# A change to a kernel

A Trainium2 kernel in raw Bass. Each change is traced through the code before it is run; then its result is given, and at the end why.

## The inputs

From the reference program:

~~~python
D_MODEL = 2048
BATCH = 1
SEQ = 256
DEPTH = 1
CHUNK = 64
Q_BLOCK = 128
HEAD_DIM = 128
D_MIX = D_MODEL
D_SB = D_MIX // 2
D_CH = D_MIX - D_SB
N_HEADS_SB = D_SB // HEAD_DIM
N_HEADS_CH = D_CH // HEAD_DIM
LEFT_CHUNKS = 8
BAND = LEFT_CHUNKS + 1
REL_CLIP = 256
N_REL = REL_CLIP + CHUNK
D_IN = 4 * D_SB + 4 * D_CH
NORM_EPS = 1e-6
NEG_BIG = -1e30
MLA_NOPE = 128
MLA_ROPE = 64
MLA_V = 128
MLA_HEADS = D_MODEL // MLA_V
MLA_Q_RANK = 768
MLA_KV_RANK = 512
MLA_QK = MLA_NOPE + MLA_ROPE
ROPE_THETA = 10000.0
SWA_HEAD_DIM = 64
SWA_HEADS = D_MODEL // SWA_HEAD_DIM
SWA_KV_HEADS = 4
SWA_GROUP = SWA_HEADS // SWA_KV_HEADS
WINDOW = 128
BLOCK = 128
REL_BUCKETS = 32
REL_MAX_DIST = 128
D_FF = 5632
CONV_WIDTH = 3
EPS = 1e-6
NEG = -1e30
MLA_IN = MLA_Q_RANK + MLA_KV_RANK + MLA_ROPE
SWA_Q = SWA_HEADS * SWA_HEAD_DIM
SWA_KV = SWA_KV_HEADS * SWA_HEAD_DIM
N_BRANCH = 2
IN_COLS = MLA_IN + SWA_Q + 2 * SWA_KV + N_BRANCH * D_MODEL
_drawn_inputs = setup_inputs
def setup_inputs(seed=0):
    out = dict(first_inputs(seed))
    for name, value in second_inputs(seed + 1).items():
        if name != "x":
            out[name + "_2"] = value
    return out
def setup_inputs(seed=0):
    import zlib
    import numpy as np
    out = dict(_drawn_inputs(seed))
    spreads = {}
    factors = {'norm_g': 6.122,
     'q_norm_g': 8.0,
     'k_norm_g': 8.0,
     'rel_bias': 8.0,
     'g_q_lat_2': 50.392,
     'g_kv_lat_2': 23.096,
     'sinks_2': 56.128,
     'conv_b_2': 200.0,
     'c_2': 3.509,
     'w_ada_2': 3.298,
     'b_ada_2': 8.0,
     'g_pre_mix_2': 8.0,
     'g_post_mix_2': 8.0,
     'w_in_2': 4.818,
     'w_uq_2': 5.144,
     'w_ukv_2': 4.839,
     'rel_bias_2': 44.38,
     'w_o_2': 4.82,
     'g_pre_ffn_2': 8.0,
     'g_post_ffn_2': 8.0,
     'w_up_2': 4.689,
     'conv_w_2': 4.679,
     'w_down_2': 4.686}
    for name, (base, spread) in spreads.items():
        noise = np.random.default_rng([zlib.crc32(name.encode()), seed]).standard_normal(out[name].shape)
        drawn = base * np.exp(spread * noise) if base else spread * noise
        out[name] = __import__('jax').numpy.asarray(drawn.astype(out[name].dtype))
    for name, factor in factors.items():
        out[name] = (out[name] * factor).astype(out[name].dtype)
    return out
~~~

## The kernel

This version passes the check below. Parts that the changes do not touch are left out, as marked.

~~~python
from contextlib import ExitStack, contextmanager
import numpy as np
import concourse.bass as bass
from concourse import mybir
F32 = mybir.dt.float32
F32R = mybir.dt.float32r
BF16 = mybir.dt.bfloat16
ALU = mybir.AluOpType
ACT = mybir.ActivationFunctionType
AX = mybir.AxisListType
ds = bass.ds
P = 128
SEQ = 256
ST = SEQ // P
D = 2048
KT = D // P
PANEL = 512
SLOTS = KT // 2
AHEAD = 3
RING = 4
EPS = 1e-6
NEG = -1e30
HD = 128
N_A = N_B = 8
CHUNK = 64
REL_CLIP = 256
N_REL = REL_CLIP + CHUNK
MLA_H, ROPE, Q_RANK, KV_RANK = 16, 64, 768, 512
# ... lines 29 to 32 left out
FF = 5632
FT = FF // P
# ... lines 35 to 37 left out
C_ADA, C_CONVB, C_CONVW = 128, 256, 384
PARAM_ROWS = [108, 96, FT * 2, FT * 2, FT * 2, FT * 2]
SH1, SC1, GT1, SH2, SC2, GT2 = range(6)
class Tally:
    def __init__(self, eng, credits):
        self.eng, self.credits = eng, credits
# ... lines 44 to 47 left out
        if self.i is not None and key in self.stride:
# ... lines 49 to 52 left out
    def ready(self, sem, k=1):
        return self._next(("ready", sem.name), k) + self.credits.get(sem.name, 0)
    def free(self, sem, k=1):
        return self._next(("free", sem.name), k)
    def skip(self, sem, k=1, what="ready"):
        self._next((what, sem.name), k)
    @contextmanager
    def loop(self, n, **strides):
        keys = {}
        for name, k in strides.items():
            what, sem = name.split("_", 1)
            keys[(what, sem)] = k
        before = dict(self.count)
        with self.eng.Fori(0, n) as i:
            self.i, self.stride = i, keys
            yield i
            self.i = None
        for key in {*self.count, *keys}:
            moved = self.count.get(key, 0) - before.get(key, 0)
            if moved != keys.get(key, 0):
                raise ValueError(f"{key}: moved {moved}, stride {keys.get(key, 0)}")
            self.count[key] = before.get(key, 0) + n * moved
def block_kernel(nc, x, norm_g, w_in, q_norm_g, k_norm_g, rel_bias, w_out, c_2, w_ada_2, b_ada_2,
# ... lines 76 to 79 left out
    with ctx:
# ... lines 81 to 83 left out
        credits = {"chunk_used": RING, "acc_free0": 1, "acc_free1": 1,
# ... lines 85 to 89 left out
        def sem(name):
            s = ctx.enter_context(nc.semaphore(name))
            semaphores[name] = s
            return s
        raw = sb("raw", [P, RING, 1024])
        w_hi = sb("w_hi", [P, RING, 1024], F32R)
        w_lo = sb("w_lo", [P, RING, 1024], F32R)
        aT_hi = sb("aT_hi", [P, KT, SEQ], F32R)
        aT_lo = sb("aT_lo", [P, KT, SEQ], F32R)
# ... lines 99 to 101 left out
        arena = sb("arena", [P, 19584])
        def rows(at, width):
            return arena[:, at:at + ST * width].rearrange("p (s n) -> p s n", s=ST)
        X = rows(0, D)
        QKV_B = rows(0, 3 * N_B * HD)
        QKV_A = rows(6144, 3 * N_A * HD)
        ADA_1 = arena[:, 12288:12288 + 2 * D]
        ADA_SC2 = arena[:, 16384:16384 + D]
        PARAM = arena[:, 16384:16384 + 768].rearrange("p (t n) -> p t n", t=6)
        Q = rows(0, MLA_H * (HD + ROPE))
        KV = rows(6144, MLA_H * 2 * HD)
        LATR = rows(6144, LAT)
        QS = rows(14336, SWA_H * SWA_D)
        KVS = rows(18432, 2 * SWA_G * SWA_D)
        KR = rows(19456, ROPE)
        MIX = rows(4096, D)
        G_MIX = arena[:, 8192:8192 + D]
# ... lines 119 to 124 stand in the diff
        ADA_GT2 = arena[:, 17408:17408 + D]
        stage = sb("stage", [P, ST, 2, HD])
        qkT = sb("qkT", [P, 2 * SEQ])
        s_sb = sb("s_sb", [P, 2, 384])
        pT = sb("pT", [P, 2, 384])
        bias = sb("bias", [P, 1024])
# ... lines 131 to 145 left out
        stat = sb("stat", [P, 16])
# ... lines 147 to 152 left out
        squares = sb("squares", [P, 4 * ST])
# ... lines 154 to 156 left out
        PS = ctx.enter_context(nc.psum_tensor("PS", [P, 8, 512], F32))
        B_T, B_S0, B_S1, B_P, B_O = 2, 3, 4, 5, 7
        B_G = 6
        B_UP1 = 4
# ... lines 161 to 164 left out
        conv_g = [s_sb[:, 0, 0:SEQ], pT[:, 0, 0:SEQ]]
        conv_u = [s_sb[:, 1, 0:SEQ], pT[:, 1, 0:SEQ]]
# ... lines 167 to 170 left out
        landed = [sem(f"landed{i}") for i in range(RING)]
        hi_ready, lo_ready = sem("hi_ready"), sem("lo_ready")
        chunk_used = sem("chunk_used")
# ... lines 174 to 178 left out
        ada_done = sem("ada_done")
# ... lines 180 to 183 left out
        stored = sem("stored")
# ... lines 185 to 189 left out
        var_ready, std_ready = sem("var_ready"), sem("std_ready")
# ... lines 191 to 201 left out
        sb_w_done, sb_o_ready, sb_o_done = sem("sb_w_done"), sem("sb_o_ready"), sem("sb_o_done")
        ada_cols, mod_ready = sem("ada_cols"), sem("mod_ready")
        win_cols, win_ready, win_stored = sem("win_cols"), sem("win_ready"), sem("win_stored")
        x_saved = sem("x_saved")
        kr_staged, kr_T, kr_ready = sem("kr_staged"), sem("kr_T"), sem("kr_ready")
        acc_zeroed, row_landed, ffn_row_landed = sem("acc_zeroed"), sem("row_landed"), sem("ffn_row_landed")
# ... lines 208 to 215 stand in the diff
        block = ctx.enter_context(nc.Block())
        PE_PANEL = dict(ready_lo_ready=8, free_acc_free0=1, free_acc_free1=1)
        LANDED = {f"ready_landed{r}": 16 for r in range(RING)}
        ACT_PANEL = dict(**{k: 2 * v for k, v in LANDED.items()}, free_chunk_used=8)
        DVE_PANEL = dict(ready_hi_ready=8)
        START_B = (1, 3)
        COLUMNS = ((0, 1), (2, 3), (4,), (5,), (6,), (7,), (), ())
        def due(slot, after, start, before):
            j, odd = divmod(slot - after, 2)
            who = start if j >= 0 else before
            return None if odd or who is None else (*who, j % 4)
        N_PANELS = 16 + 4 + 3 + 1 + 6 + 8 + 4 + 4 + 4 + 4
        @block.sync
        def _(sp):
            T = Tally(sp, credits)
            n_raw, n_ada, n_bias = [0], [0], [0]
            def load(src, first=False):
                m = n_raw[0]
                n_raw[0] += 1
                if not first:
                    sp.wait_ge(lo_ready, T.ready(lo_ready))
# ... lines 237 to 239 left out
                sp.dma_start(dst, src).then_inc(landed[m % RING], 16)
            def load_chunk(w, j, c0, first=False):
                load(w[2 * P * j:2 * P * (j + 1), ds(c0, PANEL)].rearrange("(k p) n -> p k n", p=P), first)
            def load_ada(row, c0):
                j = n_ada[0] % 2
                n_ada[0] += 1
                sp.wait_ge(ada_done, T.free(ada_done))
                sp.dma_start(ada_raw[:, j, :], w_ada_2[0, ds(row, P), c0:c0 + 1024]).then_inc(ada_landed[j], 16)
# ... lines 248 to 266 left out
            for s in range(ST):
                sp.dma_start(X[:, s, :], x[0, s * P:(s + 1) * P, :]).then_inc(x_landed, 16)
            for j in range(2):
                load_chunk(W_IN, j, 4 * N_A * HD, first=True)
            for t, r, src, n in [(0, C_NORM, norm_g, KT), (0, C_PREMIX, g_pre_mix_2, KT),
# ... lines 272 to 275 left out
                sp.dma_start(PARAM[r:r + n, t, :], src.rearrange("a (r n) -> (a r) n", n=P)).then_inc(par_landed, 16)
            sp.dma_start(PARAM[0:2 * FT, 3:6, :], conv_w_2[0].rearrange("t (r n) -> r t n", n=P)).then_inc(par_landed, 16)
# ... lines 278 to 280 left out
            sp.dma_start(sink[:], bass.AP(sinks_2.tensor, 0, [[0, P], [1, SWA_H]])).then_inc(misc_landed, 16)
            sp.dma_start(hot, bucket_hot).then_inc(misc_landed, 16)
            sp.wait_ge(const_ready, 1)
            sp.dma_start(table[0:BUCKETS, :], rel_bias_2).then_inc(misc_landed, 16)
# ... lines 285 to 289 left out
            def chunk_bias(h):
                b = n_bias[0] % 2
                n_bias[0] += 1
                sp.wait_ge(bias_used, T.free(bias_used))
                for q0 in (0, CHUNK):
                    first, end = 2 * P * b + CHUNK - q0, 2 * P * (b + 1)
                    src = bass.AP(rel_bias.tensor, h * N_REL, [[1, CHUNK], [1, end - first]])
                    sp.dma_start(bias[q0:q0 + CHUNK, first:end], src).then_inc(bias_landed[b], 16)
# ... lines 298 to 334 left out
            def window_bias(i, slot):
# ... lines 336 to 340 left out
                sp.wait_ge(bias_used, T.free(bias_used))
# ... lines 342 to 344 left out
            sp.wait_ge(win_stored, 16)
            sp.wait_ge(s_read, T.ready(s_read, N_B + MLA_H))
# ... lines 347 to 352 left out
            def load_down(kt, half):
                load(w_down_2[0, ds(kt * P, P), 1024 * half:1024 * (half + 1)])
            panels(4, W_O, 0, lambda j: load_up(j, 0), ada_piece(SH2, 8), free_ada_done=4)
            def up_panel(p, kt=None, last=False):
                for slot in range(SLOTS):
                    if slot + RING < SLOTS:
                        load_up(slot + RING, p * 256)
                    elif last:
                        load_down(slot // 2 - 2, slot % 2)
                    else:
                        load_up(slot + RING - SLOTS, p * 256 + 256)
                    if kt is not None and slot in (1, 5):
                        load_ada(kt * P, GT2 * D + 1024 * (slot // 4))
            up_panel(0)
            with T.loop(KT, ready_lo_ready=8, free_ada_done=2) as i:
                up_panel(i + 1, i)
            with T.loop(4, ready_lo_ready=8) as i:
                up_panel(i + (KT + 1))
            up_panel(21, last=True)
            with T.loop(FT // 2 - 1, ready_lo_ready=4) as i:
# ... lines 373 to 386 stand in the diff
            def select(dst, keep_if, base, channel, step, fill):
                return nc.gpsimd.affine_select(out=dst, in_=dst, compare_op=keep_if, fill=fill, base=base,
                                               pattern=[[step, dst.shape[1]]], channel_multiplier=channel)
            for k, (dst, v) in enumerate(((ident, 0.0), (ident_b, 0.0), (tri, -1.0), (below, 1.0), (neg_b, NEG),
                                          (ones, 1.0), (minus1, -1.0), (zero_c, 0.0))):
                nc.gpsimd.memset(dst[:], v).then_inc(pool_step, 1)
# ... lines 393 to 407 left out
            def stage_sb(h):
                pool.wait_ge(sb_transposed, T.free(sb_transposed))
# ... lines 410 to 412 left out
            pool.wait_ge(acc_free[1], credits["acc_free1"] + 9)
            pool.wait_ge(qk_transposed, credits["qk_transposed"] + N_B)
# ... lines 415 to 418 left out
            for s in range(ST):
                nc.gpsimd.dma_start(X[:, s, :], x[0, s * P:(s + 1) * P, :]).then_inc(x_again, 16)
            pool.wait_ge(s_read, credits["s_read"] + N_B)
# ... lines 422 to 425 left out
            def rope(dst, src, done):
                half = ROPE // 2
                nc.gpsimd.tensor_tensor(tmp_r[:, :, 0:half], src[:, :, half:ROPE], sinT[:, :, 0:half], ALU.mult)
                nc.gpsimd.tensor_tensor(tmp_r[:, :, half:ROPE], src[:, :, 0:half], sinT[:, :, half:ROPE], ALU.mult)
                nc.gpsimd.tensor_tensor(dst, src, cosT, ALU.mult).then_inc(pool_step, 1)
                pool.wait_ge(pool_step, T.ready(pool_step))
                nc.gpsimd.tensor_tensor(dst, dst, tmp_r, ALU.add).then_inc(done, 1)
# ... lines 433 to 438 left out
            for s in range(ST):
                nc.gpsimd.dma_start(x1_dram[s * P:(s + 1) * P, :], X[:, s, :]).then_inc(x_saved, 16)
            pool.wait_ge(rope_landed, 32)
            pool.wait_ge(acc_free[1], credits["acc_free1"] + 16 + 4 + 3)
            rope(stage_r, KR[:], kr_staged)
            pool.wait_ge(kr_T, 1)
            def stage_mla(h):
                pool.wait_ge(qk_transposed, T.free(qk_transposed))
# ... lines 447 to 449 left out
            pool.wait_ge(acc_free[1], credits["acc_free1"] + 16 + 4 + 4 + 6 + 1)
# ... lines 451 to 454 left out
            pool.wait_ge(o_ready, credits["o_ready"] + N_B + MLA_H // 2)
            nc.gpsimd.memset(ADA_GT1, 0.0).then_inc(acc_zeroed, 1)
            def stage_swa(group, j):
                pool.wait_ge(qk_transposed, T.free(qk_transposed))
# ... lines 459 to 464 left out
            pool.wait_ge(acc_free[1], credits["acc_free1"] + 16 + 4 + 4 + 6 + 8 + 1)
# ... lines 466 to 468 left out
            pool.wait_ge(o_ready, credits["o_ready"] + N_B + MLA_H)
# ... lines 470 to 472 left out
            pool.wait_ge(gates_used, credits["gates_used"] + 4 + 4 + 4)
            nc.gpsimd.dma_start(B_MIX, bass.AP(b_ada_2.tensor, GT1 * D, [[0, P], [1, D]])).then_inc(row_landed, 16)
            for s in range(ST):
                nc.gpsimd.dma_start(X[:, s, :], x1_dram[s * P:(s + 1) * P, :]).then_inc(x_again, 16)
            pool.wait_ge(rows_T, 8 + 8 + 8 + 5 + 8)
            nc.gpsimd.memset(ADA_GT2, 0.0).then_inc(acc_zeroed, 1)
            pool.wait_ge(acc_zeroed, 6)
# ... lines 480 to 490 stand in the diff
            n = [0]
            def split():
                m = n[0]
                n[0] += 1
                act.wait_ge(landed[m % RING], T.ready(landed[m % RING], 16))
                act.wait_ge(chunk_used, T.free(chunk_used))
                nc.scalar.activation(w_hi[:, m % RING, :], raw[:, m % RING, :], ACT.Copy).then_inc(hi_ready, 1)
            give(act, "qkT_full", "pT_full", "sb_qkT", "sb_w_done")
            nc.scalar.preload_act_table_set("natural_log_exp_and_others")
            def square(src, total):
                width = src.shape[-1]
                dst = full[:, 0:width] if width <= PANEL else \
                    PS[:, B_T:B_T + 4, :].rearrange("p b n -> p (b n)")[:, 0:width]
                nc.scalar.activation(dst, src, ACT.Square, accum_out=total).then_inc(act_step, 1)
                act.wait_ge(act_step, T.ready(act_step))
            def root(at, n=ST):
                act.wait_ge(std_ready, T.ready(std_ready))
                r = stat[:, 8 + at:8 + at + n]
                nc.scalar.activation(r, stat[:, at:at + n], ACT.Ln).then_inc(act_step, 1)
                act.wait_ge(act_step, T.ready(act_step))
                nc.scalar.activation(r, r, ACT.Exp, scale=-0.5).then_inc(var_ready, 1)
            def columns_hi(j, dst, gain=None, shift=None, banks=B_T):
                act.wait_ge(rows_T, T.ready(rows_T))
                bank = PS[:, banks + j % 4, :]
# ... lines 515 to 527 left out
            def after_T(kind, j=0):
                act.wait_ge(qk_transposed, T.ready(qk_transposed))
                act.wait_ge(scores_done, T.free(scores_done))
# ... lines 531 to 539 left out
            def after_S(kind, i=None, j=None):
                act.wait_ge(nm_full, T.ready(nm_full))
                act.wait_ge(p_transposed, T.free(p_transposed))
# ... lines 543 to 545 left out
                for e in range(n):
# ... lines 547 to 549 left out
                    for t, (a, b) in enumerate(((0, P), (P, 384))):
                        last = nc.scalar.activation(s_sb[:, e, a:b], s_sb[:, e, a:b], ACT.Exp,
                                                    bias=smx[:, 4 + n * t + e:5 + n * t + e],
                                                    accum_out=smx[:, 8 + n * t + e:9 + n * t + e])
                last.then_inc(p_done, 1)
            def after_P(kind):
                act.wait_ge(p_transposed, T.ready(p_transposed))
                act.wait_ge(o_ready, T.free(o_ready))
# ... lines 558 to 560 left out
            def squares_b(p):
                for s in range(ST):
                    act.wait_ge(acc_free[s], T.ready(acc_free[s]))
                    for j in range(PANEL // HD):
                        nc.scalar.activation(full[:, 0:HD], QKV_B[:, s, ds(p * PANEL + j * HD, HD)], ACT.Square,
                                             accum_out=mean_b[:, s, ds(p * (PANEL // HD) + j, 1)]).then_inc(act_step, 1)
                        act.wait_ge(act_step, T.ready(act_step))
            def sb_T():
                act.wait_ge(sb_transposed, T.ready(sb_transposed))
                act.wait_ge(sb_zdone, T.free(sb_zdone))
# ... lines 571 to 684 left out
            act.nop().then_inc(var_ready, 1)
# ... lines 686 to 701 left out
            for slot in range(SLOTS):
                split()
                if slot == 0:
# ... lines 705 to 708 left out
                    act.nop().then_inc(var_ready, 1)
# ... lines 710 to 715 left out
            nc.scalar.activation(krT, PS[0:ROPE, B_O, 0:SEQ], ACT.Copy).then_inc(kr_ready, 1)
            act.wait_ge(x_saved, 32)
            for c in range(3):
                for _ in range(QT):
                    split()
                for half in range(2):
                    for s in range(ST):
                        products(s if half else 0, QT)
                        nc.scalar.activation(Q[:, s, 1024 * c + PANEL * half:1024 * c + PANEL * (half + 1)],
                                             PS[:, 2 * half + s, :], ACT.Copy).then_inc(acc_free[s], 1)
# ... lines 726 to 744 left out
            def mix_squares(p):
                for s in range(ST):
                    products(s)
                    square(PS[:, s, :], squares[:, ds(p + 4 * s, 1)])
                    act.nop().then_inc(gate_ready, 1)
            first_panel(aT_hi)
            nc.scalar.preload_act_table_set("natural_log_exp_and_others")
            mix_squares(0)
            with T.loop(3, **GATED, ready_act_step=2) as i:
                for slot in range(SLOTS):
                    split()
                mix_squares(i + 1)
            act.nop().then_inc(var_ready, 1)
            root(0)
            for j in range(2 * ST):
                s, half = j // 2, j % 2
                act.wait_ge(x2_ready, j + 1)
                square(X[:, s, 1024 * half:1024 * (half + 1)], squares[:, 2 * s + half:2 * s + half + 1])
# ... lines 763 to 773 stand in the diff
                last.then_inc(conv_a, 1)
# ... lines 775 to 816 stand in the diff
            T = Tally(dve, credits)
            n = [0]
            def split():
                m = n[0]
                n[0] += 1
                dve.wait_ge(hi_ready, T.ready(hi_ready))
                nc.vector.tensor_tensor(w_lo[:, m % RING, :], raw[:, m % RING, :], w_hi[:, m % RING, :].bitcast(F32),
                                        ALU.subtract).then_inc(lo_ready, 1)
            def link(ins):
                ins.then_inc(dve_step, 1)
                dve.wait_ge(dve_step, T.ready(dve_step))
            give(dve, "acc_free0", "acc_free1", "ada_done", "s_read", "o_done", "bias_used", "conv_d", "y_done", "gates_used",
                 "sb_o_done")
            def products(s, chunks=SLOTS):
                if s == 0:
                    dve.wait_ge(acc_ready, T.ready(acc_ready))
                else:
                    dve.wait_ge(chunk_used, T.ready(chunk_used, chunks))
# ... lines 835 to 853 left out
            def ada(acc, half, kt):
# ... lines 855 to 858 left out
                dve.wait_ge(ada_done, T.ready(ada_done, 0))
                nc.vector.scalar_tensor_tensor(out=part, in0=ada_raw[:, j, :], scalar=silu_c[:, ds(kt, 1)],
                                               in1=part, op0=ALU.mult, op1=ALU.add).then_inc(ada_done, 1)
                T.skip(ada_done)
            n_ada = [0]
            def mod_columns(parts, more=False):
                dve.wait_ge(ada_cols, T.ready(ada_cols))
                for j, part in enumerate(parts):
                    base = mod[:, part, :] if more else col[:, C_ADA + KT * part:C_ADA + KT * (part + 1)]
# ... lines 868 to 870 left out
            def gain(j, g, part):
                dve.wait_ge(mod_ready, T.ready(mod_ready, 0))
                nc.vector.scalar_tensor_tensor(out=gains[:, j, :], in0=mod[:, part, :], scalar=1.0,
                                               in1=col[:, g:g + KT], op0=ALU.add, op1=ALU.mult).then_inc(mod_ready, 1)
                dve.wait_ge(mod_ready, T.ready(mod_ready))
            def mean(at, widths, parts=1):
                dve.wait_ge(var_ready, T.ready(var_ready))
# ... lines 878 to 889 left out
            def inverse_rms(at, n=ST):
                dve.wait_ge(var_ready, T.ready(var_ready))
                newton(stat[:, 8 + at:8 + at + n], stat[:, at:at + n], smx[:, 0:n])
# ... lines 893 to 897 left out
            def columns_lo(j, dst, hi, gain=None, shift=None, banks=B_T):
                dve.wait_ge(aT_hi_ready, T.ready(aT_hi_ready))
                bank = PS[:, banks + j % 4, :]
# ... lines 901 to 908 left out
                if gain is not None:
# ... lines 910 to 914 left out
                    bank = full
# ... lines 916 to 1191 left out
            dve.wait_ge(gates_used, credits["gates_used"] + 4 + 4 + 4)
            nc.vector.nop().then_inc(rows_ready, 2)
            def o_slot(slot):
                ada_piece(ADA_SH2[1], 0, slot, 8)
                if slot in (3, 6):
                    half = slot // 6
                    cols = slice(1024 * half, 1024 * (half + 1))
                    dve.wait_ge(spread_done, half + 1)
                    dve.wait_ge(row_landed, 32)
                    nc.vector.tensor_tensor(B_MIX[:, cols], PS[:, B_G:B_G + 2, :].rearrange("p b n -> p (b n)"),
                                            B_MIX[:, cols], ALU.add).then_inc(g_read, 1)
                    dve.wait_ge(g_read, half + 1)
                    link(nc.vector.tensor_tensor(G_MIX[:, cols], B_MIX[:, cols], G_MIX[:, cols], ALU.mult))
            def o_out(i):
                for s in range(ST):
                    gated(s, squares=True)
                    nc.vector.tensor_tensor(MIX[:, s, ds(i * PANEL, PANEL)], PS[:, s, :], G_MIX[:, ds(i * PANEL, PANEL)],
                                            ALU.mult).then_inc(acc_free[s], 1)
            dve.wait_ge(acc_zeroed, 5)
            first_panel(o_slot, aT_lo, aT_hi)
            o_out(0)
            with T.loop(3, **OUTP, ready_gate_ready=2) as i:
                for slot in range(SLOTS):
                    split()
# ... lines 1216 to 1218 left out
            inverse_rms(0)
            for s in range(ST):
                dve.wait_ge(acc_free[s], 1 + N_PANELS)
            dve.wait_ge(x_again, 64)
            for j in range(2 * ST):
                s, cols = j // 2, slice(1024 * (j % 2), 1024 * (j % 2 + 1))
                nc.vector.scalar_tensor_tensor(out=X[:, s, cols], in0=MIX[:, s, cols], scalar=stat[:, 8 + s:9 + s],
                                               in1=X[:, s, cols], op0=ALU.mult, op1=ALU.add).then_inc(x2_ready, 1)
            mod_columns((SH2,), more=True)
# ... lines 1228 to 1237 stand in the diff
                            op0=ALU.mult, op1=ALU.add)
                    if tap:
                        link(last)
                last.then_inc(conv_d, 1)
            def product(pair, b):
# ... lines 1243 to 1249 stand in the diff
                        taps(before + (slot - 1), slot - 1, (0 if odd else B_UP1) + slot - 1)
                    if slot in (4, 5):
# ... lines 1252 to 1257 stand in the diff
            UP = dict(ready_hi_ready=16, ready_conv_a=4, ready_dve_step=4, ready_conv_s=4)
            with T.loop(8, **UP, ready_ada_landed0=32, ready_ada_landed1=32, ready_ada_done=4) as i:
                up_panel(i * 4, True, i * 2)
                up_panel(i * 4 + 2, False, i * 2 + 1)
# ... lines 1262 to 1302 stand in the diff
            n = [0]
            give(pe, "chunk_used", "qk_transposed", "scores_done", "p_transposed", "o_ready", "sb_transposed",
                 "sb_zdone", "sb_cum", "sb_o_ready")
            def three(dst, a_hi, a_lo, w_h, w_l, first, last, weights_first=False):
                if weights_first:
                    passes = ((w_h, a_hi), (w_h, a_lo), (w_l, a_hi))
                else:
                    passes = ((a_hi, w_h), (a_hi, w_l), (a_lo, w_h))
                for j, (l, r) in enumerate(passes):
                    mm = pe.matmul(dst, l, r, start=first and j == 0, stop=last and j == 2)
                return mm
            def chunk(slot, kts, a_hi=None, a_lo=None, width=PANEL, k0=0):
                a_hi, a_lo = a_hi or aT_hi, a_lo or aT_lo
                m = n[0] % RING
                n[0] += 1
                pe.wait_ge(lo_ready, T.ready(lo_ready))
                wh = w_hi[:, m, :].rearrange("p (k n) -> p k n", k=2)
                wl = w_lo[:, m, :].rearrange("p (k n) -> p k n", k=2)
                for s in range(ST):
                    if slot == 0:
                        pe.wait_ge(acc_free[s], T.free(acc_free[s]))
                    for k in range(2):
                        kt = 2 * slot + k
                        mm = three(PS[:, s, 0:width], a_hi[:, k0 + kt, s * P:(s + 1) * P], a_lo[:, k0 + kt, s * P:(s + 1) * P],
                                   wh[:, k, 0:width], wl[:, k, 0:width], kt == 0, kt == kts - 1)
                    if slot == kts // 2 - 1 and s == 0:
                        mm.then_inc(acc_ready, 1)
                mm.then_inc(chunk_used, 1)
# ... lines 1331 to 1340 left out
            def first_panel(src, scale=None, banks=B_T, step=None, need=lambda slot: slot + 1):
                step = step or (lambda slot: chunk(slot, KT))
                pe.wait_ge(rows_ready, T.ready(rows_ready, 2))
                base = T.ready(aT_ready, 8) - 8
                for j in range(4):
                    transpose_group(j, src, scale, banks)
                for slot in range(SLOTS):
                    pe.wait_ge(aT_ready, base + need(slot))
# ... lines 1349 to 1351 left out
            def spread(acc, bank, parts):
                for b, part in enumerate(parts):
                    mm = pe.matmul(PS[:, bank + b, :], ones[:], acc[:, PANEL * part:PANEL * (part + 1)], start=True,
                                   stop=True)
                mm.then_inc(spread_done, 1)
            def ada_reduce(acc, parts=1):
                for k in range(parts * KT):
                    mm = pe.matmul(PS[:, B_O, k:k + 1], acc[:, P * k:P * (k + 1)], ones[:, 0:1], start=True, stop=True)
                mm.then_inc(ada_cols, 1)
            def head_T(kind, j=0):
                pe.wait_ge(stage_full, T.ready(stage_full))
                pe.wait_ge(qkT_full, T.free(qkT_full))
# ... lines 1364 to 1370 left out
            def head_S(kind):
                pe.wait_ge(qkT_full, T.ready(qkT_full))
                pe.wait_ge(s_read, T.free(s_read))
                for e in range(2 if kind == "swa" else 1):
                    p0, p1 = (SWA_D * e, SWA_D * (e + 1)) if kind == "swa" else (0, P)
                    for t in range(ST):
                        dst = PS[:, B_S0 + e, P * t:P * t + P * (t + 1)]
                        mm = pe.matmul(dst, qkT[p0:p1, P * t:P * (t + 1)], qkT[p0:p1, SEQ:SEQ + P * (t + 1)],
                                       start=True, stop=kind != "mla")
                        if kind == "mla":
                            mm = pe.matmul(dst, qrT[:, P * t:P * (t + 1)], krT[:, 0:P * (t + 1)], start=False, stop=True)
# ... lines 1382 to 1389 left out
            def head_O(kind, v, heads=1, w=HD):
                pe.wait_ge(pT_full, T.ready(pT_full))
                pe.wait_ge(o_done, T.free(o_done))
                for e in range(heads):
# ... lines 1394 to 1396 left out
                    mm = pe.matmul(dst, pT[:, e, 2 * P:3 * P], v(1), start=False, stop=True)
# ... lines 1398 to 1490 left out
            base = T.ready(aT_ready, 5) - 5
# ... lines 1492 to 1505 left out
            pe.wait_ge(ada_done, credits["ada_done"] + 64 + 32)
            pe.wait_ge(mod_ready, 1)
            ada_reduce(ADA_SC2)
            for c in range(3):
                for kt in range(QT):
                    m = n[0] % RING
                    n[0] += 1
                    pe.wait_ge(lo_ready, T.ready(lo_ready))
                    for half in range(2):
                        for s in range(ST):
                            if kt == 0 and half == 0:
                                pe.wait_ge(acc_free[s], T.free(acc_free[s], 2 if c else 1))
                            cols = slice(PANEL * half, PANEL * (half + 1))
                            mm = three(PS[:, 2 * half + s, :], latT_hi[:, kt, s * P:(s + 1) * P],
                                       latT_lo[:, kt, s * P:(s + 1) * P], w_hi[:, m, cols], w_lo[:, m, cols],
                                       kt == 0, kt == QT - 1)
                            if kt == QT - 1 and (half, s) != (1, 1):
                                mm.then_inc(acc_ready, 1)
                    mm.then_inc(chunk_used, 1)
            for s in range(ST):
                T.skip(acc_free[s], 1, "free")
            pe.wait_ge(ada_done, credits["ada_done"] + 64 + 32 + 16)
# ... lines 1528 to 1544 left out
            def o_step(slot):
                chunk(slot, KT)
                if slot in (2, 5):
                    if slot == 2:
                        pe.wait_ge(ada_done, credits["ada_done"] + 64 + 32 + 16 + 32)
# ... lines 1550 to 1556 left out
            pe.wait_ge(ada_done, credits["ada_done"] + 64 + 96)
            ada_reduce(ADA_SH2[1])
            def up_chunk(slot, odd):
                m = n[0] % RING
                n[0] += 1
                pe.wait_ge(lo_ready, T.ready(lo_ready))
                wh = w_hi[:, m, :].rearrange("p (k n) -> p k n", k=4)
                wl = w_lo[:, m, :].rearrange("p (k n) -> p k n", k=4)
                for e in range(2):
                    if slot == 0:
                        pe.wait_ge(conv_d, T.free(conv_d))
                    for k in range(4):
                        kt = 4 * (slot // 2) + k
                        mm = three(PS[:, (B_UP1 if odd else 0) + 2 * (slot % 2) + e, 0:SEQ], aT_hi[:, kt, :], aT_lo[:, kt, :],
                                   wh[:, k, P * e:P * (e + 1)], wl[:, k, P * e:P * (e + 1)],
                                   kt == 0, kt == KT - 1, weights_first=True)
                mm.then_inc(chunk_used, 1)
            pe.wait_ge(acc_free[0], 1 + N_PANELS)
            pe.wait_ge(acc_free[1], 1 + N_PANELS)
            first_panel(lambda s, k: X[:, s, P * k:P * (k + 1)], lambda k: 0, B_UP1, lambda slot: up_chunk(slot, False),
                        lambda slot: 2 * (slot // 2) + 2)
            with T.loop(10, ready_lo_ready=16, free_conv_d=4) as i:
                for odd in (True, False):
                    for slot in range(SLOTS):
# ... lines 1581 to 1614 stand in the diff
        "rope_cos", "rope_sin", "bucket_hot"]
def rope_tables():
    inv = (np.float32(10000.0) ** (-np.arange(0, ROPE, 2, dtype=np.float32) / np.float32(ROPE))).astype(np.float32)
    angle = np.arange(SEQ, dtype=np.float32)[:, None] * inv[None, :]
    cos, sin = np.cos(angle).astype(np.float32), np.sin(angle).astype(np.float32)
    return np.concatenate([cos, cos], 1), np.concatenate([-sin, sin], 1)
# ... lines 1621 to 1647 left out
~~~

## The check

Each version is built for the chip and then run in the instruction-level simulator with its race detector on. The run must end, and the outputs must be finite and agree with the reference within bounds. A version can fail by a data race, a semaphore race, a deadlock, NaN or inf, wrong values, a read of memory that it has not written, or a refusal by the build. The simulator fills memory that was never written with NaN and refuses most reads of bytes that still belong to an earlier tile.

## Change 1, to the kernel above

~~~diff
--- before.py
+++ after.py
@@ -119,6 +119,7 @@
         G_FFN = arena[:, 4096:4096 + D]
         H_FFN = rows(6144, D)
         YT = arena[:, 6144:6144 + FT * SEQ].rearrange("p (f t) -> p f t", f=FT)
+        JUNK = arena[:, 10240:10240 + 8 * PANEL].rearrange("p (b n) -> p b n", b=8)
         B_MIX = arena[:, 4096:4096 + D]
         ADA_GT1 = arena[:, 6144:6144 + D]
         ADA_SH2 = [arena[:, at:at + D] for at in (14336, 10240)]
@@ -208,8 +209,7 @@
         spread_done, g_read, g_copied = sem("spread_done"), sem("g_read"), sem("g_copied")
         conv_a, conv_d, conv_s, y_done = sem("conv_a"), sem("conv_d"), sem("conv_s"), sem("y_done")
         y_hi, y_ready = sem("y_hi"), sem("y_ready")
-        down_done, y_scaled, fin_ready, last_ready = (
-            sem("down_done"), sem("y_scaled"), sem("fin_ready"), sem("last_ready"))
+        down_done, h_ready, fin_ready = sem("down_done"), sem("h_ready"), sem("fin_ready")
         def give(eng, *names):
             for name in names:
                 eng.nop().then_inc(semaphores[name], credits[name])
@@ -373,14 +373,11 @@
                 for j in range(2):
                     for half in range(2):
                         load_down(i * 2 + (2 + j), half)
-            for j in range(2 * ST):
-                s, cols = j // 2, slice(1024 * (j % 2), 1024 * (j % 2 + 1))
-                if j < 2 * ST - 1:
-                    sp.wait_ge(fin_ready, j + 1)
-                else:
-                    sp.wait_ge(last_ready, 1)
+            for j in range(4 * ST):
+                s, cols = j // 4, slice(PANEL * (j % 4), PANEL * (j % 4 + 1))
+                sp.wait_ge(fin_ready, j + 1)
                 sp.dma_start(out[0, s * P:(s + 1) * P, cols], X[:, s, cols]).then_inc(stored, 16)
-            sp.wait_ge(stored, 16 * 2 * ST)
+            sp.wait_ge(stored, 16 * 4 * ST)
         @block.gpsimd
         def _(pool):
             T = Tally(pool, credits)
@@ -480,11 +477,6 @@
             nc.gpsimd.dma_start(ADA_GT2[0:1, :], b_ada_2[:, GT2 * D:(GT2 + 1) * D]).then_inc(ffn_row_landed, 16)
             pool.wait_ge(rows_ready, 12)
             nc.gpsimd.dma_start(G_FFN, bass.AP(g_post_ffn_2.tensor, 0, [[0, P], [1, D]])).then_inc(ffn_row_landed, 16)
-            for j in range(2 * ST - 1):
-                cols = slice(1024 * (j % 2), 1024 * (j % 2 + 1))
-                pool.wait_ge(y_scaled, j + 1)
-                nc.gpsimd.tensor_tensor(X[:, j // 2, cols], X[:, j // 2, cols], H_FFN[:, j // 2, cols], ALU.add)\
-                    .then_inc(fin_ready, 1)
         @block.scalar
         def _(act):
             T = Tally(act, credits)
@@ -763,11 +755,13 @@
             act.nop().then_inc(var_ready, 1)
             root(2)
             act.wait_ge(mod_ready, T.ready(mod_ready, 4))
-            def taps(pair, b, bank):
-                if b == 0:
+            def taps(pair, b, bank, parts=(0, 1)):
+                if b == 0 and len(parts) == 2:
                     act.wait_ge(chunk_used, T.ready(chunk_used, SLOTS))
-                act.wait_ge(y_done, T.free(y_done))
-                for k, (dst, tile) in enumerate(((conv_g[b], pair), (conv_u[b], pair + FT))):
+                if 0 in parts:
+                    act.wait_ge(y_done, T.free(y_done))
+                for k in parts:
+                    dst, tile = ((conv_g[b], pair), (conv_u[b], pair + FT))[k]
                     last = nc.scalar.activation(dst, PS[:, bank + 2 * k, 0:SEQ], ACT.Identity,
                                                 bias=col[:, ds(tile + C_CONVB, 1)],
                                                 scale=col[:, ds(tile + (C_CONVW + 2 * P), 1)])
@@ -775,42 +769,56 @@
             def silu(b):
                 act.wait_ge(conv_d, T.ready(conv_d))
                 nc.scalar.activation(conv_g[b], conv_g[b], ACT.Silu).then_inc(conv_s, 1)
-            def up_panel(before, odd):
+            def y_split(kt, slot):
+                nc.scalar.activation(aT_hi[:, slot, :], YT[:, ds(kt, 1), :].rearrange("p a t -> p (a t)"),
+                                     ACT.Copy).then_inc(y_hi, 1)
+            def up_panel(before, odd, last=False):
                 for slot in range(SLOTS):
                     split()
                     if slot < 2:
                         taps(before + slot, slot, (0 if odd else B_UP1) + slot)
                     if slot in (3, 4):
                         silu(slot - 3)
+                        if last:
+                            y_split(slot - 3, slot - 3)
+                    if last and slot == 6:
+                        act.wait_ge(spread_done, 3)
+                        nc.scalar.activation(ADA_GT2, PS[:, 0:4, :].rearrange("p b n -> p (b n)"), ACT.Copy)\
+                            .then_inc(g_copied, 1)
+                    if last and slot == 7:
+                        for b in range(2):
+                            taps(42 + b, b, B_UP1 + b, (0,))
             first_panel(aT_hi, lambda k: gains[:, 1, k:k + 1], lambda k: mod[:, SH2, k:k + 1], banks=B_UP1)
             with T.loop(10, **{k: 4 * v for k, v in LANDED.items()}, free_chunk_used=16,
                         ready_chunk_used=16, free_y_done=4, ready_conv_d=4) as i:
                 up_panel(i * 4, True)
                 up_panel(i * 4 + 2, False)
-            up_panel(40, True)
-            for b in range(2):
-                taps(42 + b, b, B_UP1 + b)
-            act.wait_ge(spread_done, 3)
-            nc.scalar.activation(ADA_GT2, PS[:, 0:4, :].rearrange("p b n -> p (b n)"), ACT.Copy).then_inc(g_copied, 1)
+            up_panel(40, True, last=True)
             for b in range(2):
                 silu(b)
-            def y_split(kt, slot):
-                nc.scalar.activation(aT_hi[:, slot, :], YT[:, ds(kt, 1), :].rearrange("p a t -> p (a t)"),
-                                     ACT.Copy).then_inc(y_hi, 1)
-            y_split(0, 0)
+            act.wait_ge(chunk_used, T.ready(chunk_used, SLOTS))
+            for b in range(2):
+                taps(42 + b, b, B_UP1 + b, (1,))
+            split()
+            split()
+            split()
+            y_split(2, 0)
+            split()
             act.wait_ge(y_done, credits["y_done"] + FT)
-            with T.loop(FT // 2 - 1, **LANDED, free_chunk_used=4) as i:
+            with T.loop(FT // 2 - 2, **LANDED, free_chunk_used=4) as i:
                 for j in range(2):
                     split()
-                    y_split(i * 2 + (j + 1), (j + 1) % 2)
+                    y_split(i * 2 + (j + 3), (j + 1) % 2)
                     split()
             split()
             y_split(FT - 1, 1)
             nc.scalar.preload_act_table_set("natural_log_exp_and_others")
             for s in range(ST):
-                act.wait_ge(down_done, s + 1)
-                nc.scalar.activation(H_FFN[:, s, :], PS[:, 4 * s:4 * s + 4, :].rearrange("p b n -> p (b n)"),
-                                     ACT.Square, accum_out=stat[:, s:s + 1]).then_inc(var_ready, 1)
+                for b in range(4):
+                    act.wait_ge(down_done, 4 * s + b + 1)
+                    last = nc.scalar.activation(JUNK[:, 4 * s + b, :], PS[:, 4 * s + b, :], ACT.Square,
+                                                accum_out=squares[:, 4 * s + b:4 * s + b + 1])
+                last.then_inc(var_ready, 1)
                 root(s, 1)
         @block.vector
         def _(dve):
@@ -1228,10 +1236,11 @@
             mean(2, [D], 2)
             inverse_rms(2)
             diagonals(2)
-            def taps(pair, b, bank):
+            def taps(pair, b, bank, parts=(0, 1)):
                 dve.wait_ge(conv_a, T.ready(conv_a))
                 for tap, shift in ((1, 1), (0, 2)):
-                    for k, (dst, tile) in enumerate(((conv_g[b], pair), (conv_u[b], pair + FT))):
+                    for k in parts:
+                        dst, tile = ((conv_g[b], pair), (conv_u[b], pair + FT))[k]
                         last = nc.vector.scalar_tensor_tensor(
                             out=dst[:, shift:SEQ], in0=PS[:, bank + 2 * k, 0:SEQ - shift],
                             scalar=col[:, ds(tile + (C_CONVW + P * tap), 1)], in1=dst[:, shift:SEQ],
@@ -1243,7 +1252,11 @@
                 dve.wait_ge(conv_s, T.ready(conv_s))
                 nc.vector.tensor_tensor(YT[:, ds(pair, 1), :].rearrange("p a t -> p (a t)"), conv_g[b], conv_u[b],
                                         ALU.mult).then_inc(y_done, 1)
-            def up_panel(before, odd, kt=None):
+            def y_split(kt, slot):
+                dve.wait_ge(y_hi, T.ready(y_hi))
+                nc.vector.tensor_tensor(aT_lo[:, slot, :], YT[:, ds(kt, 1), :].rearrange("p a t -> p (a t)"),
+                                        aT_hi[:, slot, :].bitcast(F32), ALU.subtract).then_inc(y_ready, 1)
+            def up_panel(before, odd, kt=None, last=False):
                 for slot in range(SLOTS):
                     split()
                     if slot in (1, 2):
@@ -1252,6 +1265,12 @@
                         product(before + (slot - 4), slot - 4)
                     if slot in (0, 6) and kt is not None:
                         ada(ADA_GT2, slot // 6, kt)
+                    if last and slot == 7:
+                        dve.wait_ge(y_done, credits["y_done"] + FT - 2)
+                        for b in range(2):
+                            y_split(b, b)
+                        for b in range(2):
+                            taps(42 + b, b, B_UP1 + b, (0,))
             first_panel(lambda slot: None, aT_lo, aT_hi, lambda k: gains[:, 1, k:k + 1], lambda k: mod[:, SH2, k:k + 1],
                         banks=B_UP1)
             dve.wait_ge(ffn_row_landed, 32)
@@ -1262,41 +1281,58 @@
             with T.loop(2, **UP) as i:
                 up_panel(i * 4 + 32, True)
                 up_panel(i * 4 + 34, False)
-            up_panel(40, True)
+            up_panel(40, True, last=True)
             for b in range(2):
-                taps(42 + b, b, B_UP1 + b)
+                taps(42 + b, b, B_UP1 + b, (1,))
+            split()
+            dve.wait_ge(conv_d, credits["conv_d"] + FT + 2)
             for b in range(2):
                 product(42 + b, b)
-            def y_split(kt, slot):
-                dve.wait_ge(y_hi, T.ready(y_hi))
-                nc.vector.tensor_tensor(aT_lo[:, slot, :], YT[:, ds(kt, 1), :].rearrange("p a t -> p (a t)"),
-                                        aT_hi[:, slot, :].bitcast(F32), ALU.subtract).then_inc(y_ready, 1)
-            dve.wait_ge(y_done, credits["y_done"] + FT - 2)
-            y_split(0, 0)
+            split()
+            split()
+            y_split(2, 0)
+            split()
             dve.wait_ge(y_done, credits["y_done"] + FT)
-            dve.wait_ge(g_copied, 1)
-            nc.vector.tensor_tensor(G_FFN, ADA_GT2, G_FFN, ALU.mult)
-            with T.loop(FT // 2 - 1, ready_hi_ready=4, ready_y_hi=2) as i:
+            with T.loop(FT // 2 - 2, ready_hi_ready=4, ready_y_hi=2) as i:
                 for j in range(2):
                     split()
-                    y_split(i * 2 + (j + 1), (j + 1) % 2)
+                    y_split(i * 2 + (j + 3), (j + 1) % 2)
                     split()
             split()
             y_split(FT - 1, 1)
-            for s in range(ST):
+            dve.wait_ge(g_copied, 1)
+            link(nc.vector.tensor_tensor(G_FFN, ADA_GT2, G_FFN, ALU.mult))
+            def gained(s, b):
+                dve.wait_ge(down_done, 4 * s + b + 1)
+                nc.vector.tensor_tensor(H_FFN[:, s, PANEL * b:PANEL * (b + 1)], PS[:, 4 * s + b, :],
+                                        G_FFN[:, PANEL * b:PANEL * (b + 1)], ALU.mult).then_inc(h_ready, 1)
+            def mean_square(s):
                 dve.wait_ge(var_ready, T.ready(var_ready))
                 v = stat[:, s:s + 1]
+                link(nc.vector.tensor_reduce(v, squares[:, 4 * s:4 * s + 4], AX.X, ALU.add))
                 nc.vector.tensor_scalar(v, v, 1.0 / D, EPS, ALU.mult, ALU.add).then_inc(std_ready, 1)
-                inverse_rms(s, 1)
-                for half in range(2):
-                    cols = slice(1024 * half, 1024 * (half + 1))
-                    nc.vector.scalar_tensor_tensor(
-                        out=H_FFN[:, s, cols],
-                        in0=PS[:, 4 * s + 2 * half:4 * s + 2 * half + 2, :].rearrange("p b n -> p (b n)"),
-                        scalar=stat[:, 8 + s:9 + s], in1=G_FFN[:, cols], op0=ALU.mult, op1=ALU.mult)\
-                        .then_inc(y_scaled, 1)
-            dve.wait_ge(y_scaled, 2 * ST)
-            nc.vector.tensor_tensor(X[:, 1, 1024:], X[:, 1, 1024:], H_FFN[:, 1, 1024:], ALU.add).then_inc(last_ready, 1)
+            def final(s, b):
+                cols = slice(PANEL * b, PANEL * (b + 1))
+                nc.vector.scalar_tensor_tensor(out=X[:, s, cols], in0=H_FFN[:, s, cols], scalar=stat[:, 8 + s:9 + s],
+                                               in1=X[:, s, cols], op0=ALU.mult, op1=ALU.add).then_inc(fin_ready, 1)
+            for b in range(4):
+                gained(0, b)
+            mean_square(0)
+            gained(1, 0)
+            inverse_rms(0, 1)
+            dve.wait_ge(h_ready, 4)
+            final(0, 0)
+            gained(1, 1)
+            final(0, 1)
+            gained(1, 2)
+            final(0, 2)
+            gained(1, 3)
+            mean_square(1)
+            final(0, 3)
+            inverse_rms(1, 1)
+            dve.wait_ge(h_ready, 8)
+            for b in range(4):
+                final(1, b)
         @block.tensor
         def _(pe):
             T = Tally(pe, credits)
@@ -1581,34 +1617,53 @@
                         up_chunk(slot, odd)
             for slot in range(SLOTS):
                 up_chunk(slot, True)
-            pe.wait_ge(ada_done, credits["ada_done"] + 64 + 96 + 32)
-            pe.wait_ge(conv_d, credits["conv_d"] + FT - 2)
-            spread(ADA_GT2, 0, range(4))
-            pe.wait_ge(g_copied, 1)
-            def down(j, first=False, last=False):
-                pe.wait_ge(y_ready, T.ready(y_ready))
-                at = [(n[0] + half) % RING for half in range(2)]
-                n[0] += 2
-                for s in range(ST):
-                    if first and s == 1:
-                        pe.wait_ge(conv_d, credits["conv_d"] + FT)
-                    for half in range(2):
-                        if s == 0:
-                            pe.wait_ge(lo_ready, T.ready(lo_ready))
-                        for c in range(2):
-                            cols = slice(PANEL * c, PANEL * (c + 1))
-                            mm = three(PS[:, 4 * s + 2 * half + c, :], aT_hi[:, j, s * P:(s + 1) * P],
-                                       aT_lo[:, j, s * P:(s + 1) * P], w_hi[:, at[half], cols], w_lo[:, at[half], cols],
-                                       first, last)
-                        if s == ST - 1 and not last:
-                            mm.then_inc(chunk_used, 1)
+                if slot == 4:
+                    pe.wait_ge(ada_done, credits["ada_done"] + 64 + 96 + 32)
+                    pe.wait_ge(conv_d, credits["conv_d"] + FT - 2)
+                    spread(ADA_GT2, 0, range(4))
+            def down(j, at, s, half, first, last, lo=False, used=False):
+                if lo:
+                    pe.wait_ge(lo_ready, T.ready(lo_ready))
+                for c in range(2):
+                    cols = slice(PANEL * c, PANEL * (c + 1))
+                    mm = three(PS[:, 4 * s + 2 * half + c, :], aT_hi[:, j, s * P:(s + 1) * P],
+                               aT_lo[:, j, s * P:(s + 1) * P], w_hi[:, at, cols], w_lo[:, at, cols], first, last)
                     if last:
                         mm.then_inc(down_done, 1)
-            down(0, first=True)
-            with T.loop(FT // 2 - 1, ready_y_ready=2, ready_lo_ready=4) as i:
+                if used:
+                    mm.then_inc(chunk_used, 1)
+            def taken():
+                n[0] += 2
+                return [(n[0] - 2 + half) % RING for half in range(2)]
+            pe.wait_ge(g_copied, 1)
+            at = [taken(), taken()]
+            for s in range(ST):
+                if s == 1:
+                    pe.wait_ge(conv_d, credits["conv_d"] + FT + 2)
                 for j in range(2):
-                    down((j + 1) % 2)
-            down(1, last=True)
+                    if s == 0:
+                        pe.wait_ge(y_ready, T.ready(y_ready))
+                    for half in range(2):
+                        down(j, at[j][half], s, half, j == 0, False, lo=s == 0, used=s == 1)
+            with T.loop(FT // 2 - 2, ready_y_ready=2, ready_lo_ready=4) as i:
+                for j in range(2):
+                    pe.wait_ge(y_ready, T.ready(y_ready))
+                    here = taken()
+                    for s in range(ST):
+                        for half in range(2):
+                            down(j, here[half], s, half, False, False, lo=s == 0, used=s == 1)
+            at = [taken(), taken()]
+            base = T.ready(lo_ready, 4) - 4
+            for j in range(2):
+                T.skip(y_ready)
+            for s in range(ST):
+                for half in range(2):
+                    for j in range(2):
+                        if s == 0 and half == 0:
+                            pe.wait_ge(y_ready, FT - 1 + j)
+                        if s == 0:
+                            pe.wait_ge(lo_ready, base + 2 * j + half + 1)
+                        down(j, at[j][half], s, half, False, j == 1)
 _INS = ["x", "norm_g", "w_in", "q_norm_g", "k_norm_g", "rel_bias", "w_out", "c_2", "w_ada_2", "b_ada_2", "g_pre_mix_2",
         "g_post_mix_2", "w_in_2", "g_q_lat_2", "w_uq_2", "g_kv_lat_2", "w_ukv_2", "rel_bias_2", "sinks_2", "w_o_2",
         "g_pre_ffn_2", "g_post_ffn_2", "w_up_2", "conv_w_2", "conv_b_2", "w_down_2",
~~~

### Trace

1. Hunks in order.
   - `JUNK` is arena columns 10240:14336, as eight 512-wide slices. `h_ready` replaces `y_scaled`, and `last_ready` goes.
   - SP stores eight 512-column pieces on `fin_ready` 1..8. Pool loses its final adds.
   - ACT `taps` gets `parts`. The last `up_panel` gains `y_split` at slots 3 and 4, the gate copy at slot 6 and half-taps at slot 7. The down loop shrinks to 20 trips. Squares go bank by bank into `squares` 0..7.
   - DVE gets matching half-taps, early `y_split`, and `gained`, `mean_square` and `final`.
   - PE moves `spread` to after slot 4 and reorders the first and last pairs of down tiles.

2. How far does `split` run ahead of PE? The old down phase has 21*4 + 1 = 85 splits for 44*2 = 88 chunks. Three were therefore split earlier, which agrees with `AHEAD = 3`. In `up_panel(40)` slot s splits panel chunk s+3, and slots 5, 6, 7 split down chunks D0, D1, D2. `act.wait_ge(chunk_used, T.free(chunk_used))` with credit `RING` = 4 means that slot s waits for PE chunk s-1.

3. Does ACT overwrite `aT_hi[:, 0]` while PE reads it? `up_chunk` uses `kt = 4 * (slot // 2) + k`, so kt 0 and 1 are read in chunks 0 and 1 only. At slot 3 ACT has waited for chunk 2, at slot 4 for chunk 3. YT tiles 0 and 1 are old and covered by the `y_done` waits in `taps`. DVE writes `aT_lo` at slot 7, behind a `hi_ready` that ACT issued after chunk 6. Closed.

4. Do the half-taps read finished g banks? Even slots of the odd panel write banks 4 and 5, and the last such slot is 6 (kt 12..15). ACT's slot 7 split waited for chunk 6. Chunk 7 writes banks 6 and 7. The u half follows `act.wait_ge(chunk_used, T.ready(chunk_used, SLOTS))`. Closed.

5. Spread. PE waits for `conv_d` at credits + 42, which DVE reaches at slot 2, so banks 0..3 are released. ACT waits for `spread_done` 3 at slot 6, while chunk 4 needed only the slot 1 split. No cycle. The copy over `ADA_GT2` follows PE's reads, and `g_copied` orders PE's first down write to banks 0..3.

6. `conv_d` reaches 42 + 2 + 2 = 46 = FT+2. The two later `silu` calls wait for 43 and 44, which are the two g halves. `product` waits for `conv_s` and for `conv_d` FT+2, so `conv_u` is complete. PE waits for the same FT+2 before writing banks 4..7. ACT's part 1 needs chunk 7 and, behind the two `silu` calls, the two g halves. No cycle.

7. Down splits: 3 + 4 + 80 + 1 = 88 on both engines. `y_split(2, 0)` comes after split D5, which waits for D1, the last user of tile 0. PE increments D0..D3 in order at s == 1. DVE splits D3 before its `conv_d` wait, so PE's s = 0 can finish. First loop trip: D7 waits for D3, then tile 3 goes to slot 1; D9 waits for D5, then tile 4 goes to slot 0. A middle trip, i = 10: D47 waits for D43, then tile 23; D49 waits for D45, then tile 24. Last trip writes tiles 41 and 42. D87 waits for D83, then tile 43. Closed.

8. PE tail: chunks D84..D87, with `base + 2 * j + half + 1` giving base+1, +3, +2, +4. Tiles 42 and 43 need `y_ready` 43 and 44, and 44 y_splits exist. Each bank takes j = 0 then j = 1, and `down_done` rises once per bank, 1..8, in bank order. The tally strides 2 and 4 match the body.

9. Memory at the end. `H_FFN` is 6144:10240, `JUNK` 10240:14336, tile 43 of YT begins at 17152, and `G_FFN` is 4096:6144. All reads of YT precede `down_done` through `y_ready`. `gained` and `JUNK` do not overlap. `link` covers `G_FFN`.

10. Statistics. `squares` has 8 columns. `var_ready` comes as squares 0, root 0, squares 1, root 1, and DVE waits in that order. `root(0)` waits for `std_ready`, which `mean_square(0)` gives after four `gained` calls that need only PE. `h_ready` 4 and 8 cover the H reads. `final` issues `fin_ready` in SP's order. Closed.

11. PSUM banks at the end. ACT runs `act.wait_ge(down_done, 4 * s + b + 1)` and then Square on `PS[:, 4 * s + b, :]`. DVE runs `dve.wait_ge(down_done, 4 * s + b + 1)` and then multiplies from `PS[:, 4 * s + b, :]`. Is there an order between them? For bank 0 both wait for `down_done` 1 and nothing else after it. `g_copied` and the `G_FFN` link come earlier. ACT's `var_ready` is awaited by DVE only in `mean_square(0)`, after all four `gained(0, b)`. ACT waits for nothing of DVE's before its squares of s = 0. Both engines read all 128 partitions of bank 0 unordered, and banks 1, 2 and 3 likewise.

12. Does read against read matter? The Trainium skill's PSUM page says that any two different engines on one bank and quadrant at once raise a collision, ScalarE read with VectorE read included, and that the readers mostly get wrong data. The old tail kept them apart: ACT squared the four banks of one s, raised `var_ready`, and only then did DVE read them. For s = 1, `gained(1, 0)` follows `mean_square(0)`, but ACT's squares of banks 4..7 are not ordered with the s = 1 reads either.

13. Weighing. Ring reuse, semaphore totals and arena overlaps all close. The remaining fault is the pair of unordered reads of one PSUM bank, met first at bank 0 after `down_done` 1, where both engines are released by the same increment. Whether the detector treats two reads as a conflict is the one uncertainty. If it does not, the values are right and the version passes. By the bank rule the forecast is a PSUM bank conflict.

Verdict before the run: it fails with a data race (chance of passing: 45 in 100).

### Result

The version failed with a data race.

~~~text
PsumBankConflict: PSUM bank conflict (core 0): DVE READ(PS) and the earlier Activation READ(PS) both use PSUM bank 0, partitions 0-31, and nothing orders them: the earlier instruction is Activation instruction #1368 and engine DVE is only synchronized with Activation instructions through #1367.
Prior Instruction I-4573 : ACT Activation wait:S[down_done]>=1 out=[dt.float32@arena_set+10240:[[19584, 128], [1, 512]], dt.float32@squares_set:[[8, 128], [1, 1]]] in=[dt.float32@PS_set:[[4096, 128], [1, 512]], 0, 1, 0] func=ActivationFunctionType.Square 
Current Instruction I-7637 : DVE TensorTensor wait:S[down_done]>=1 out=[dt.float32@arena_set+6144:[[19584, 128], [1, 512]]] in=[dt.float32@PS_set:[[4096, 128], [1, 512]], dt.float32@arena_set+4096:[[19584, 128], [1, 512]]] op=AluOpType.mult  update:S[h_ready]++1
~~~

## Trying a fix

Step 11 found this fault. DVE I-7637 is `gained(0, 0)`, writing `arena_set+6144`. ACT I-4573 is the bank 0 Square, writing `arena_set+10240`. Both wait only for `down_done>=1`; DVE is synchronized through #1367, one short of #1368. Each bank read needs a count from its Square.

~~~diff
--- before.py
+++ after.py
@@ -211,4 +211,5 @@
         y_hi, y_ready = sem("y_hi"), sem("y_ready")
         down_done, h_ready, fin_ready = sem("down_done"), sem("h_ready"), sem("fin_ready")
+        bank_squared = sem("bank_squared")
         def give(eng, *names):
             for name in names:
@@ -817,7 +818,6 @@
                 for b in range(4):
                     act.wait_ge(down_done, 4 * s + b + 1)
-                    last = nc.scalar.activation(JUNK[:, 4 * s + b, :], PS[:, 4 * s + b, :], ACT.Square,
-                                                accum_out=squares[:, 4 * s + b:4 * s + b + 1])
-                last.then_inc(var_ready, 1)
+                    nc.scalar.activation(JUNK[:, 4 * s + b, :], PS[:, 4 * s + b, :], ACT.Square,
+                                         accum_out=squares[:, 4 * s + b:4 * s + b + 1]).then_inc(bank_squared, 1)
                 root(s, 1)
         @block.vector
@@ -1305,8 +1305,8 @@
             def gained(s, b):
                 dve.wait_ge(down_done, 4 * s + b + 1)
+                dve.wait_ge(bank_squared, 4 * s + b + 1)
                 nc.vector.tensor_tensor(H_FFN[:, s, PANEL * b:PANEL * (b + 1)], PS[:, 4 * s + b, :],
                                         G_FFN[:, PANEL * b:PANEL * (b + 1)], ALU.mult).then_inc(h_ready, 1)
             def mean_square(s):
-                dve.wait_ge(var_ready, T.ready(var_ready))
                 v = stat[:, s:s + 1]
                 link(nc.vector.tensor_reduce(v, squares[:, 4 * s:4 * s + 4], AX.X, ALU.add))
~~~

All eight DVE bank reads now follow their Square. `mean_square` runs after `bank_squared` 4 or 8, so its own `var_ready` wait and the matching increment leave together; `root` still pairs with `inverse_rms`. ACT's second four squares need only `std_ready` from `mean_square(0)`, which precedes `gained(1, 0)`, so no cycle forms. One semaphore is added. The remaining risk is a fault in the reordered tail that this stop hid. Chance of passing: 84 in 100.

The patched version passed the check.

The run confirms that eight `bank_squared` increments and the matching waits in `gained` close the conflict without a deadlock; the patched version was not run on a chip. It is a cure. What it gives up is both engines reading one bank at once; the kept `down_done` wait is redundant. The forecast's "need only `std_ready`" is false: ACT's second four squares also wait for `down_done` 5 to 8.

## Why change 1 failed

The deciding rule is in the message and on the Trainium skill's PSUM page: two different engines that access one bank and quadrant need an order between them, although neither writes. Before the change `var_ready` rose after the Square over all four banks of an s, and DVE waited for it ahead of its own reads.

A chip would be exposed too: the page measured ScalarE-read with VectorE-read collisions, with status 1004 and mostly wrong reader data. This kernel on a chip: not run.

The trace in hindsight. The forecast was right. Step 11 decided it, and step 12 supplied the rule and named what protected the old tail.

One sentence of step 11 is false as worded: "ACT waits for nothing of DVE's before its squares of s = 0". ACT waits for DVE's `y_done` at `credits["y_done"] + FT`. Those increments precede every `gained`, so they put no order between the two reads of bank 0.

The result settles step 13's doubt: the detector does count two reads. The s = 1 exposure named in step 12 is absent from the patched version, where `gained` waits for `bank_squared` at every s and b.

To carry over. When two different engines access one PSUM bank and quadrant, check that semaphore waits, direct or through a chain, order one access after the other, even where both only read. One matmul increment that releases both readers does not order them with each other.
